# Opening modulation phase: staging of the adaptive-norm weights, evacuation of the modulation rows, and matmul order in the first input projection

A Trainium2 kernel in Tile, reviewed for correctness before it was run.

## The reference

~~~python
import math
import jax, jax.numpy as jnp
from jax import lax
import numpy as np
D_MODEL = 1024
BATCH = 1
SEQ = 512
DEPTH = 1
GRID_W = 64
CTX_LEN = 256
CHUNK = 64
EPS = 1e-6
A_HEADS = 4
A_DK = 128
A_DV = 128
A_WIDTH = A_HEADS * A_DK
B_HEADS = 4
B_DK = 128
B_DV = 128
B_WIDTH = B_HEADS * B_DV
B_CONV = 5
C_WIDTH = 512
C_GROUP = 16
C_GROUPS = C_WIDTH // C_GROUP
C_STATE = 64
N_BRANCH = 3
D_FF = 4 * D_MODEL
IN_SIZES = (A_WIDTH, A_HEADS * A_DV, 2 * A_WIDTH, A_HEADS * A_DV,
            2 * B_HEADS * B_DK + B_HEADS * B_DV, B_WIDTH, 2 * B_HEADS, 2 * B_HEADS,
            C_WIDTH, N_BRANCH * D_MODEL)
IN_SPLITS = tuple(int(s) for s in np.cumsum(IN_SIZES)[:-1])
D_IN = int(sum(IN_SIZES))
kernel_name = 'hybrid_hgrn2_gdn_s5_prefix_dit'
def _rmsnorm(x, w):
    xf = x.astype(jnp.float32)
    y = xf * lax.rsqrt(jnp.mean(xf * xf, axis=-1, keepdims=True) + EPS)
    return (y * w.astype(jnp.float32)).astype(x.dtype)
def _modulate(h, shift, scale):
    return h * (1.0 + scale) + shift
def _heads(a, n_heads):
    b, n, _ = a.shape
    return a.reshape(b, n, n_heads, -1).transpose(0, 2, 1, 3)
def _merge_heads(a):
    b, h, n, d = a.shape
    return a.transpose(0, 2, 1, 3).reshape(b, n, h * d)
def _l2norm(a):
    return a * lax.rsqrt(jnp.sum(a * a, axis=-1, keepdims=True) + EPS)
def _to_chunks(a):
    b, h, n = a.shape[:3]
    return jnp.moveaxis(a.reshape((b, h, n // CHUNK, CHUNK) + a.shape[3:]), 2, 0)
def _from_chunks(a):
    a = jnp.moveaxis(a, 0, 2)
    return a.reshape(a.shape[:2] + (-1,) + a.shape[4:])
def _gla_chunked(q, k, v, log_f, s0):
    incl = jnp.tril(jnp.ones((CHUNK, CHUNK), dtype=bool))
    def step(s, inp):
        qc, kc, vc, gc = inp
        cum = jnp.cumsum(gc, axis=2)
        diff = cum[:, :, :, None, :] - cum[:, :, None, :, :]
        decay = jnp.where(incl[:, :, None], jnp.exp(jnp.minimum(diff, 0.0)), 0.0)
        att = jnp.einsum('bhtd,bhsd,bhtsd->bhts', qc, kc, decay)
        o = (jnp.einsum('bhts,bhsv->bhtv', att, vc)
             + jnp.einsum('bhtd,bhdv->bhtv', qc * jnp.exp(cum), s))
        last = cum[:, :, -1:, :]
        s = (s * jnp.exp(last[:, :, 0, :, None])
             + jnp.einsum('bhsd,bhsv->bhdv', kc * jnp.exp(last - cum), vc))
        return s, o
    s_fin, o = lax.scan(step, s0, (_to_chunks(q), _to_chunks(k), _to_chunks(v), _to_chunks(log_f)))
    return _from_chunks(o), s_fin
def _delta_chunked(q, k, v, beta, log_a, s0):
    incl = jnp.tril(jnp.ones((CHUNK, CHUNK), dtype=bool))
    strict = jnp.tril(jnp.ones((CHUNK, CHUNK), dtype=bool), k=-1)
    eye = jnp.eye(CHUNK, dtype=jnp.float32)
    dv = v.shape[-1]
    def step(s, inp):
        qc, kc, vc, bc, gc = inp
        cum = jnp.cumsum(gc, axis=-1)
        dmask = jnp.where(incl, jnp.exp(jnp.minimum(cum[..., :, None] - cum[..., None, :], 0.0)), 0.0)
        kb = kc * bc[..., None]
        m = jnp.where(strict, -jnp.einsum('bhtd,bhsd->bhts', kb, kc) * dmask, 0.0)
        rhs = jnp.concatenate([vc * bc[..., None], kb * jnp.exp(cum)[..., None]], axis=-1)
        sol = lax.linalg.triangular_solve(eye - m, rhs, left_side=True, lower=True, unit_diagonal=True)
        u, w = sol[..., :dv], sol[..., dv:]
        v_new = u - jnp.einsum('bhtd,bhdv->bhtv', w, s)
        att = jnp.einsum('bhtd,bhsd->bhts', qc, kc) * dmask
        o = (jnp.einsum('bhtd,bhdv->bhtv', qc * jnp.exp(cum)[..., None], s)
             + jnp.einsum('bhts,bhsv->bhtv', att, v_new))
        last = cum[..., -1:]
        s = (s * jnp.exp(last)[..., None]
             + jnp.einsum('bhsd,bhsv->bhdv', kc * jnp.exp(last - cum)[..., None], v_new))
        return s, o
    s_fin, o = lax.scan(step, s0, (_to_chunks(q), _to_chunks(k), _to_chunks(v),
                                   _to_chunks(beta), _to_chunks(log_a)))
    return _from_chunks(o), s_fin
def _bidir_scan(run, ctx_f, ctx_b, lat_f, lat_b, s0):
    flip = lambda arrs: [jnp.flip(a, axis=2) for a in arrs]
    yc_f, sc_f = run(*ctx_f, s0)
    yc_b, sc_b = run(*flip(ctx_b), s0)
    yl_f, _ = run(*lat_f, sc_f)
    yl_b, _ = run(*flip(lat_b), sc_b)
    return yc_f + jnp.flip(yc_b, axis=2), yl_f + jnp.flip(yl_b, axis=2)
def _hgrn2_prepare(q, i, f2, lb):
    b, n, _ = q.shape
    qh = _heads(jax.nn.silu(q.astype(jnp.float32)), A_HEADS)
    vh = _heads(i.astype(jnp.float32), A_HEADS)
    z = jnp.moveaxis(f2.astype(jnp.float32).reshape(b, n, 2, A_WIDTH), 2, 0)
    lbb = lb[:, None, None, :]
    fval = lbb + (1.0 - lbb) * jax.nn.sigmoid(z)
    args = [(qh, _heads(1.0 - fval[d], A_HEADS), vh, _heads(jnp.log(fval[d]), A_HEADS)) for d in range(2)]
    return args[0], args[1]
def _short_conv(x, w):
    ch = x.shape[-1]
    return lax.conv_general_dilated(x, w[:, None, :].astype(x.dtype), window_strides=(1,),
                                    padding=[(B_CONV // 2, B_CONV // 2)],
                                    dimension_numbers=('NWC', 'WIO', 'NWC'), feature_group_count=ch)
def _gdn_prepare(qkv, beta2, a2, conv_w, a_log, dt_bias):
    b, n, _ = qkv.shape
    f32 = jnp.float32
    qkv = jax.nn.silu(_short_conv(qkv, conv_w)).astype(f32)
    q, k, v = jnp.split(qkv, [B_HEADS * B_DK, 2 * B_HEADS * B_DK], axis=-1)
    q = _l2norm(_heads(q, B_HEADS)) * (B_DK ** -0.5)
    k = _l2norm(_heads(k, B_HEADS))
    v = _heads(v, B_HEADS)
    beta = jax.nn.sigmoid(beta2.astype(f32)).reshape(b, n, 2, B_HEADS).transpose(2, 0, 3, 1)
    a = a2.astype(f32).reshape(b, n, 2, B_HEADS).transpose(2, 0, 3, 1)
    g = -jnp.exp(a_log.astype(f32))[:, None, :, None] * jax.nn.softplus(a + dt_bias.astype(f32)[:, None, :, None])
    return (q, k, v, beta[0], g[0]), (q, k, v, beta[1], g[1])
def _s5_discretize(lam_re, lam_im, log_dt, b_re, b_im):
    f32 = jnp.float32
    lr = jnp.minimum(lam_re.astype(f32), -1e-4)
    li = lam_im.astype(f32)
    dt = jnp.exp(log_dt.astype(f32))[:, None]
    mag = jnp.exp(lr * dt)
    ar, ai = mag * jnp.cos(li * dt), mag * jnp.sin(li * dt)
    den = lr * lr + li * li
    cr = ((ar - 1.0) * lr + ai * li) / den
    ci = (ai * lr - (ar - 1.0) * li) / den
    br, bi = b_re.astype(f32), b_im.astype(f32)
    bbr = cr[..., None] * br - ci[..., None] * bi
    bbi = cr[..., None] * bi + ci[..., None] * br
    return ar, ai, bbr, bbi
def _complex_affine_combine(e1, e2):
    a1r, a1i, b1r, b1i = e1
    a2r, a2i, b2r, b2i = e2
    return (a2r * a1r - a2i * a1i, a2r * a1i + a2i * a1r,
            a2r * b1r - a2i * b1i + b2r, a2r * b1i + a2i * b1r + b2i)
def _s5_scan(u, ar, ai, bbr, bbi, x0r, x0i):
    n = u.shape[1]
    bur = jnp.einsum('gsc,bngc->bngs', bbr, u)
    bui = jnp.einsum('gsc,bngc->bngs', bbi, u)
    bur = bur.at[:, 0].add(ar * x0r - ai * x0i)
    bui = bui.at[:, 0].add(ar * x0i + ai * x0r)
    a_r = jnp.broadcast_to(ar, (1, n) + ar.shape)
    a_i = jnp.broadcast_to(ai, (1, n) + ai.shape)
    _, _, xr, xi = lax.associative_scan(_complex_affine_combine, (a_r, a_i, bur, bui), axis=1)
    return xr, xi
def _s5_readout(xr, xi, c_re, c_im):
    f32 = jnp.float32
    y = (jnp.einsum('gcs,bngs->bngc', c_re.astype(f32), xr)
         - jnp.einsum('gcs,bngs->bngc', c_im.astype(f32), xi))
    return y.reshape(y.shape[0], y.shape[1], C_WIDTH)
def _s5_mixer(u_ctx, u_lat, rows, lam_re, lam_im, log_dt, b_re, b_im, c_re, c_im, d_skip):
    f32 = jnp.float32
    dt = u_lat.dtype
    bsz, n, _ = u_lat.shape
    uc = u_ctx.astype(f32)
    ul = u_lat.astype(f32).reshape(bsz, rows, GRID_W, C_WIDTH).transpose(0, 2, 1, 3).reshape(bsz, n, C_WIDTH)
    gc = uc.reshape(bsz, uc.shape[1], C_GROUPS, C_GROUP)
    gl = ul.reshape(bsz, n, C_GROUPS, C_GROUP)
    x0 = jnp.zeros((bsz, C_GROUPS, C_STATE), f32)
    disc_f = _s5_discretize(lam_re[0], lam_im[0], log_dt[0], b_re, b_im)
    disc_b = _s5_discretize(lam_re[1], lam_im[1], log_dt[1], b_re, b_im)
    cfr, cfi = _s5_scan(gc, *disc_f, x0, x0)
    cbr, cbi = _s5_scan(jnp.flip(gc, axis=1), *disc_b, x0, x0)
    lfr, lfi = _s5_scan(gl, *disc_f, cfr[:, -1], cfi[:, -1])
    lbr, lbi = _s5_scan(jnp.flip(gl, axis=1), *disc_b, cbr[:, -1], cbi[:, -1])
    d = d_skip.astype(f32)
    yc = (_s5_readout(cfr, cfi, c_re, c_im) + jnp.flip(_s5_readout(cbr, cbi, c_re, c_im), axis=1) + d * uc)
    yl = (_s5_readout(lfr, lfi, c_re, c_im) + jnp.flip(_s5_readout(lbr, lbi, c_re, c_im), axis=1) + d * ul)
    yl = yl.reshape(bsz, GRID_W, rows, C_WIDTH).transpose(0, 2, 1, 3).reshape(bsz, n, C_WIDTH)
    return yc.astype(dt), yl.astype(dt)
def _norm_gate(o, w, gate):
    return _merge_heads(_rmsnorm(o, w)) * jax.nn.silu(gate.astype(jnp.float32))
def _branch_merge(oa, ga, ob, zb, yc, gate_pre, hgrn_norm_w, gdn_norm_w, w_glu, w_ba, w_bb, w_bc, w_o):
    dt = gate_pre.dtype
    ya = _norm_gate(oa, hgrn_norm_w, ga).astype(dt) @ w_ba
    yb = _norm_gate(ob, gdn_norm_w, zb).astype(dt) @ w_bb
    z = jax.nn.gelu(yc)
    ycc = (z * jax.nn.sigmoid(z @ w_glu)) @ w_bc
    g_a, g_b, g_c = jnp.split(jax.nn.sigmoid(gate_pre.astype(jnp.float32)).astype(dt), N_BRANCH, axis=-1)
    return (g_a * ya + g_b * yb + g_c * ycc) @ w_o
def _sqrelu_mlp(h, w1, w2):
    return jnp.square(jax.nn.relu(h @ w1)) @ w2
def setup_inputs(seed: int = 0) -> dict:
    key = jax.random.key(seed)
    ks = iter(jax.random.split(key, 40))
    f32 = jnp.float32
    nrm = lambda shape, scale: jax.random.normal(next(ks), shape, f32) * scale
    unif = lambda shape, lo, hi: jax.random.uniform(next(ks), shape, f32, minval=lo, maxval=hi)
    d = D_MODEL
    dt_init = jnp.exp(unif((DEPTH, 2, B_HEADS), math.log(1e-3), math.log(1e-1)))
    return {
        'x': nrm((BATCH, SEQ, d), 1.0),
        'c': nrm((BATCH, d), 1.0),
        'ctx': nrm((BATCH, CTX_LEN, d), 1.0),
        'c_ctx': nrm((d,), 1.0),
        'ada_w': nrm((DEPTH, d, 6 * d), 0.5 * d ** -0.5),
        'ada_b': nrm((DEPTH, 6 * d), 0.02),
        'norm1_w': 1.0 + nrm((DEPTH, d), 0.02),
        'w_in': nrm((DEPTH, d, D_IN), d ** -0.5),
        'hgrn_lb_logits': nrm((DEPTH, 2, A_WIDTH), 0.5),
        'hgrn_norm_w': 1.0 + nrm((DEPTH, A_DV), 0.02),
        'gdn_conv_w': nrm((DEPTH, B_CONV, 2 * B_HEADS * B_DK + B_HEADS * B_DV), B_CONV ** -0.5),
        'gdn_a_log': jnp.log(unif((DEPTH, 2, B_HEADS), 1.0, 16.0)),
        'gdn_dt_bias': dt_init + jnp.log(-jnp.expm1(-dt_init)),
        'gdn_norm_w': 1.0 + nrm((DEPTH, B_DV), 0.02),
        's5_lam_re': -0.5 + nrm((DEPTH, 2, C_GROUPS, C_STATE), 0.01),
        's5_lam_im': jnp.pi * jnp.arange(C_STATE, dtype=f32) + nrm((DEPTH, 2, C_GROUPS, C_STATE), 0.01),
        's5_log_dt': unif((DEPTH, 2, C_GROUPS), math.log(1e-3), math.log(1e-1)),
        's5_b_re': nrm((DEPTH, C_GROUPS, C_STATE, C_GROUP), (2 * C_GROUP) ** -0.5),
        's5_b_im': nrm((DEPTH, C_GROUPS, C_STATE, C_GROUP), (2 * C_GROUP) ** -0.5),
        's5_c_re': nrm((DEPTH, C_GROUPS, C_GROUP, C_STATE), C_STATE ** -0.5),
        's5_c_im': nrm((DEPTH, C_GROUPS, C_GROUP, C_STATE), C_STATE ** -0.5),
        's5_d': nrm((DEPTH, C_WIDTH), 1.0),
        's5_w_glu': nrm((DEPTH, C_WIDTH, C_WIDTH), C_WIDTH ** -0.5),
        'w_branch_a': nrm((DEPTH, A_HEADS * A_DV, d), (A_HEADS * A_DV) ** -0.5),
        'w_branch_b': nrm((DEPTH, B_WIDTH, d), B_WIDTH ** -0.5),
        'w_branch_c': nrm((DEPTH, C_WIDTH, d), C_WIDTH ** -0.5),
        'w_out': nrm((DEPTH, d, d), d ** -0.5),
        'norm2_w': 1.0 + nrm((DEPTH, d), 0.02),
        'w_ff1': nrm((DEPTH, d, D_FF), d ** -0.5),
        'w_ff2': nrm((DEPTH, D_FF, d), D_FF ** -0.5),
        'final_norm_w': 1.0 + nrm((d,), 0.02),
    }
def reference(x, c, ctx, c_ctx, ada_w, ada_b, norm1_w, w_in, hgrn_lb_logits, hgrn_norm_w,
              gdn_conv_w, gdn_a_log, gdn_dt_bias, gdn_norm_w,
              s5_lam_re, s5_lam_im, s5_log_dt, s5_b_re, s5_b_im, s5_c_re, s5_c_im, s5_d, s5_w_glu,
              w_branch_a, w_branch_b, w_branch_c, w_out, norm2_w, w_ff1, w_ff2, final_norm_w):
    bsz, n, _ = x.shape
    rows = n // GRID_W
    lb_all = jnp.cumsum(jax.nn.softmax(hgrn_lb_logits.astype(jnp.float32), axis=0), axis=0)
    lb_all = lb_all - lb_all[0]
    s0_a = jnp.zeros((bsz, A_HEADS, A_DK, A_DV), jnp.float32)
    s0_b = jnp.zeros((bsz, B_HEADS, B_DK, B_DV), jnp.float32)
    xl, xc = x, ctx
    for l in range(DEPTH):
        last = l == DEPTH - 1
        ml = [m[:, None, :] for m in jnp.split(jax.nn.silu(c) @ ada_w[l] + ada_b[l], 6, axis=-1)]
        mc = jnp.split(jax.nn.silu(c_ctx) @ ada_w[l] + ada_b[l], 6, axis=-1)
        pl = jnp.split(_modulate(_rmsnorm(xl, norm1_w[l]), ml[0], ml[1]) @ w_in[l], IN_SPLITS, axis=-1)
        pc = jnp.split(_modulate(_rmsnorm(xc, norm1_w[l]), mc[0], mc[1]) @ w_in[l], IN_SPLITS, axis=-1)
        a_cf, a_cb = _hgrn2_prepare(pc[0], pc[1], pc[2], lb_all[l])
        a_lf, a_lb = _hgrn2_prepare(pl[0], pl[1], pl[2], lb_all[l])
        oa_c, oa_l = _bidir_scan(_gla_chunked, a_cf, a_cb, a_lf, a_lb, s0_a)
        b_cf, b_cb = _gdn_prepare(pc[4], pc[6], pc[7], gdn_conv_w[l], gdn_a_log[l], gdn_dt_bias[l])
        b_lf, b_lb = _gdn_prepare(pl[4], pl[6], pl[7], gdn_conv_w[l], gdn_a_log[l], gdn_dt_bias[l])
        ob_c, ob_l = _bidir_scan(_delta_chunked, b_cf, b_cb, b_lf, b_lb, s0_b)
        yc_c, yc_l = _s5_mixer(pc[8], pl[8], rows, s5_lam_re[l], s5_lam_im[l], s5_log_dt[l],
                               s5_b_re[l], s5_b_im[l], s5_c_re[l], s5_c_im[l], s5_d[l])
        br = (hgrn_norm_w[l], gdn_norm_w[l], s5_w_glu[l], w_branch_a[l], w_branch_b[l], w_branch_c[l], w_out[l])
        xl = xl + ml[2] * _branch_merge(oa_l, pl[3], ob_l, pl[5], yc_l, pl[9], *br)
        xl = xl + ml[5] * _sqrelu_mlp(_modulate(_rmsnorm(xl, norm2_w[l]), ml[3], ml[4]), w_ff1[l], w_ff2[l])
        if not last:
            xc = xc + mc[2] * _branch_merge(oa_c, pc[3], ob_c, pc[5], yc_c, pc[9], *br)
            xc = xc + mc[5] * _sqrelu_mlp(_modulate(_rmsnorm(xc, norm2_w[l]), mc[3], mc[4]), w_ff1[l], w_ff2[l])
    return _rmsnorm(xl, final_norm_w)
_first_inputs = setup_inputs
def setup_inputs(seed=0):
    import zlib
    import numpy as np
    out = dict(_first_inputs(seed))
    spreads = {}
    factors = {}
    for name, (base, spread) in spreads.items():
        noise = np.random.default_rng([zlib.crc32(name.encode()), seed]).standard_normal(out[name].shape)
        drawn = base * np.exp(spread * noise) if base else spread * noise
        out[name] = __import__('jax').numpy.asarray(drawn.astype(out[name].dtype))
    for name, factor in factors.items():
        out[name] = (out[name] * factor).astype(out[name].dtype)
    return out
_narrow_inputs = setup_inputs
def setup_inputs(seed=0):
    out = dict(_narrow_inputs(seed))
    wider = {'ctx': 4.69,
     'c_ctx': 9.05,
     'norm1_w': 12.0,
     'hgrn_norm_w': 12.0,
     'gdn_a_log': 3.06,
     'gdn_norm_w': 12.0,
     's5_lam_re': 12.0,
     's5_lam_im': 6.06,
     's5_log_dt': 7.17,
     's5_b_re': 8.61,
     's5_b_im': 7.94,
     's5_c_re': 8.64,
     's5_c_im': 8.23,
     'norm2_w': 7.92,
     'final_norm_w': 3.1}
    for name, times in wider.items():
        mean = out[name].mean()
        out[name] = (mean + times * (out[name] - mean)).astype(out[name].dtype)
    return out
_drawn_inputs = setup_inputs
def setup_inputs(seed=0):
    import zlib
    import numpy as np
    out = dict(_drawn_inputs(seed))
    spreads = {}
    factors = {}
    for name, (base, spread) in spreads.items():
        noise = np.random.default_rng([zlib.crc32(name.encode()), seed]).standard_normal(out[name].shape)
        drawn = base * np.exp(spread * noise) if base else spread * noise
        out[name] = __import__('jax').numpy.asarray(drawn.astype(out[name].dtype))
    for name, factor in factors.items():
        out[name] = (out[name] * factor).astype(out[name].dtype)
    return out
~~~

## The kernel before

This version passed the check below.

Parts that the change does not touch are left out, as marked.

~~~python
import math
from contextlib import ExitStack, contextmanager
from fractions import Fraction
from itertools import chain
import concourse.bass as bass
import concourse.tile as tile
from concourse import mybir
from concourse._compat import with_exitstack
FT = mybir.dt.float32
FR = mybir.dt.float32r
BF = mybir.dt.bfloat16
I32 = mybir.dt.int32
I16 = mybir.dt.int16
AF = mybir.ActivationFunctionType
OP = mybir.AluOpType
MAGIC = 12582912.0
LOW = ((0, 1), (0, 4), (0, 6), (0, 7), (1, 3), (1, 4), (1, 6))
SPREAD = (5, 7)
TURN = (0, 3, 5, 6, 8, 10)
SPREAD_IN = (0, 1, 4, 5, 6)
EPS = 1e-6
Q_A, V_A, F_A, G_A, QKV_B, Z_B, BA_B, U_C, GATES = 0, 512, 1024, 2048, 2560, 4096, 4608, 4624, 5136
def ap(t, off, dims):
    return bass.AP(tensor=t.tensor, offset=t.offset + off, ap=[list(t.ap[0])] + [list(d) for d in dims])
class K:
    SBUF = {"s4": 8, "s2": 12, "sv": 1, "sp": 1, "nt": 2, "sc": 1, "hc": 2, "pst": 3, "fg": 3}
# ... lines 27 to 30 left out
    def t(self, tag, shape, dt=FT, bufs=None):
        self.n += 1
        pool = self.near if tag in ("hc", "fg") else self.pool
        return pool.tile(shape, dt, name=f"{tag}_{self.n}", tag=tag, bufs=bufs or self.SBUF[tag])
    def p(self, tag, shape):
        self.n += 1
        return self.ps.tile(shape, FT, name=f"{tag}_{self.n}", tag=tag,
                            bufs={"pj": 3, "tr": 2, "mm": 2, "att": 1}[tag])
    def d(self, name, shape, dt=FT):
        return self.dr.tile(shape, dt, name=name, tag=name)
# ... lines 41 to 148 left out
class Stream:
    def __init__(self, K, pool):
        self.K, self.pool = K, pool
    def tile(self, shape):
        self.K.n += 1
        return self.pool.tile(shape, FT, name=f"raw_{self.K.n}", tag="raw", bufs=3)
    def raw(self, src, shape):
        w = self.tile(shape)
        self.K.dma(w, src)
        return w
    def split(self, w, engine=None):
        K = self.K
        K.n += 1
        hi = self.pool.tile(list(w.shape), FR, name=f"hi_{K.n}", tag="hi", bufs=2)
        lo = self.pool.tile(list(w.shape), FR, name=f"lo_{K.n}", tag="lo", bufs=2)
        K.nc.scalar.activation(hi, w, AF.Copy)
        (engine or K.nc.vector).tensor_tensor(lo, w, hi.bitcast(FT), op=OP.subtract)
        return hi, lo
    def load(self, w, col, nk, m=128, row=0):
        src = w[row:row + 128 * nk, col:col + m].rearrange("(k p) m -> p k m", p=128)
        return self.split(self.raw(src, [128, nk, m]))
def split_act(K, hi, lo, x, scale=None, engine=None):
# ... lines 171 to 173 left out
    else:
        K.nc.scalar.activation(hi, x, AF.Copy, scale=scale)
        K.nc.vector.scalar_tensor_tensor(lo, x, scale, hi.bitcast(FT), op0=OP.mult, op1=OP.subtract)
def mm3(nc, out, wh, wl, xh, xl, start, stop):
    nc.tensor.matmul(out, wh, xh, start=start, stop=False)
    nc.tensor.matmul(out, wh, xl, start=False, stop=False)
    nc.tensor.matmul(out, wl, xh, start=False, stop=stop)
class S5:
    G = 32
    def __init__(self, K):
        self.K = K
    def load(self, lam, b, c):
        K, G = self.K, self.G
# ... lines 187 to 194 left out
    def params(self):
        K, G = self.K, self.G
# ... lines 197 to 248 left out
    def spread(self, e, x, p, g0, n, negate, o):
        K = self.K
# ... lines 251 to 264 left out
    def state_in(self):
        K, G = self.K, self.G
        nc = K.nc
        V = self.V = K.t("sv", [128, 2, G, 96])
# ... lines 269 to 271 left out
        for g0 in range(0, G, n):
            if g0 % m == 0:
                U = K.t("s4", [128, m, 96])
# ... lines 275 to 304 left out
    def load_c(self, o):
        K, G = self.K, self.G
# ... lines 307 to 319 left out
    def taps(self):
# ... lines 321 to 323 left out
        A, O = (K.t("nt", [128, 2048]) for _ in range(2))
# ... lines 325 to 352 left out
    def outputs(self):
# ... lines 354 to 375 left out
        for g0 in range(0, G, n):
            if g0 % m == 0:
                T = K.t("s4", [128, m, 128])
                K.dma(T, self.taken(self.dk[g0 // m], 0, 16, 128))
                U = K.t("s2", [128, m, 64])
                K.dma(U, self.taken(self.du[g0 // m], 32, 96, 64))
                Y = K.t("s2", [128, m, 64])
# ... lines 383 to 393 left out
class HG:
    N = 512
# ... lines 396 to 398 left out
    def context(self):
        K, FC = self.K, self.FC
# ... lines 401 to 426 left out
    def levels(self):
        K, q, F, N = self.K, self.q, self.F, self.N
        nc, v = K.nc, K.nc.vector
        Q = self.Q = K.t("s4", [128, 2, N])
        Y = self.Y = K.t("s4", [128, 2, N])
        v.tensor_tensor(Q, q[:, None].to_broadcast([128, 2, N]), F, op=OP.mult)
        v.tensor_scalar(ap(Y, N, [[-N, 2], [1, N]]), F, -1.0, 1.0, op0=OP.mult, op1=OP.add)
        A = self.A = K.t("s2", [128, 4, 128])
# ... lines 435 to 437 left out
        for lev in range(8):
            pa = K.p("att", [128, 4, 128])
            for c in range(4):
                rhs = ap(Q, 128 * c, [[2 * m, 64 // m], [N + m, 2], [1, m]]) if m else q[:, 128 * c:128 * c + 128]
                nc.tensor.matmul(pa[:, c], kd[:, 128 * c:128 * c + 128], rhs, start=True, stop=True)
            if m:
                v.copy_predicated(A, K.level[lev - 1].bitcast(I16)[:, None, :].to_broadcast([128, 4, 128]), pa)
# ... lines 445 to 447 left out
                v.tensor_tensor(yv, yv, ap(tot, ts + 1, [[2, nb], [-ts - 1, 2], [0, m]]), op=OP.mult)
                t2 = K.t(f"ht{m}" if m > 1 else "s2", [128, 2, nb], bufs=None if m == 1 else 1 if m < 64 else 2)
                v.tensor_tensor(t2, ap(tot, 0, [[ts, 2], [2, nb]]), ap(tot, 1, [[ts, 2], [2, nb]]), op=OP.mult)
                tot, ts = t2, nb
# ... lines 452 to 460 left out
    def states(self):
        K = self.K
# ... lines 463 to 472 left out
        for i in range(3):
            ps = K.p("mm", [128, 2, 128])
            s = K.t("hs", [128, 2, 128], bufs=5)
            for d in range(2):
                c = i if d else 3 - i
                nc.tensor.matmul(ps[:, d], kt[d][:, c], self.V[:, 2 + c], start=True, stop=True)
                v.scalar_tensor_tensor(s[:, d], self.S[d, i], self.tot[:, d, c:c + 1], ps[:, d], op0=OP.mult, op1=OP.add)
                self.S[d, i + 1] = s[:, d]
            yield
    def out(self, norm_w, gate, dst):
        K = self.K
        nc, v = K.nc, K.nc.vector
        po = K.p("mm", [128, 4, 128])
        for c in range(4):
            t = slice(128 * c, 128 * c + 128)
            nc.tensor.matmul(po[:, c], self.A[:, c], self.V[:, 2 + c], start=True, stop=False)
            nc.tensor.matmul(po[:, c], self.Q[:, 0, t], self.S[0, 3 - c], start=False, stop=False)
            nc.tensor.matmul(po[:, c], self.Q[:, 1, t], self.S[1, c], start=False, stop=True)
        yield
        o = K.t("s2", [128, 4, 128])
# ... lines 493 to 501 left out
def norm_heads(K, out, po, nq):
    nc, v = K.nc, K.nc.vector
    s = K.t("nh", [128, 5, 4], bufs=3)
    for i in range(4):
        nc.scalar.activation(out[:, i], po[:, i], AF.Square, accum_out=s[:, 0, i:i + 1])
# ... lines 507 to 517 left out
class GDScalars:
    def __init__(self, K, ba, a_log, dt_bias):
# ... lines 520 to 524 left out
        for c in range(6):
            nc.tensor.transpose(pt[:, c], ba[:, 128 * c:128 * c + 128], K.ident[:16, :16])
        par = K.t("par", [128, 2, 8], bufs=1)
        K.dma(par[:, 0], a_log.rearrange("(o d) h -> o (d h)", o=1).to_broadcast([128, 8]))
        K.dma(par[:, 1], dt_bias.rearrange("(o d) h -> o (d h)", o=1).to_broadcast([128, 8]))
# ... lines 530 to 555 left out
        v.tensor_copy(gg[:, 1], gd[:, 1])
        pc = K.p("tr", [128, 2, 24])
        for d, m in enumerate((K.upper, K.lower)):
            nc.tensor.matmul(pc[:, d], m, e[:, 24 * d:24 * d + 24], start=True, stop=True)
            v.tensor_copy(cv[:, d], pc[:, d].rearrange("p (c h) -> p c h", c=6))
        pr = K.p("tr", [48, 128])
        v.tensor_copy(z.rearrange("p (k c h) -> p k c h", k=4, c=6), cum.rearrange("p (c k h) -> p k c h", c=6, k=4))
        nc.tensor.transpose(pr, z, K.ident)
        row = K.t("s2", [48, 128])
        nc.scalar.activation(row, pr, AF.Copy)
        self.drow = K.d("gdrow", [4, 6, 256])
        K.dma(self.drow.rearrange("k c (h t) -> (k c h) t", h=2), row)
        s.drop("x", "g", "e", "z", "z2", "a")
class GD:
    def __init__(self, K, sc, p):
# ... lines 571 to 581 left out
        self.vtc, self.ktc = (b.rearrange("p (c h d) -> p c h d", c=2, h=2) for b in base[5:7])
        self.sm = K.t("gsm", [128, 244], bufs=2)
        self.sk = self.sm[:, 0:12].rearrange("p (c h) -> p c h", c=6)
        self.sq = self.sm[:, 12:20].rearrange("p (c h) -> p c h", c=4)
# ... lines 586 to 597 left out
    def tokens(self):
        K, sc = self.K, self.sc
        nc, v = K.nc, K.nc.vector
        sq = lambda x, out: nc.scalar.activation(K.t("gj", [128, 128], BF, bufs=2), x, AF.Square, accum_out=out)
        for c in range(0, 6, 2):
            pt = K.p("tr", [128, 2, 2, 128])
# ... lines 604 to 636 left out
    def rows(self, tag, c):
        K = self.K
        R = K.t(tag, [128, 2, 4, 128])
# ... lines 640 to 647 left out
    def units(self, x, c):
        u = self.K.t("gu", [128, 2, 2, 2], bufs=4)
        for d in range(2):
            self.K.nc.vector.tensor_copy(u[:, d], self.two(x[:, c[0], d], x[:, c[1], d]))
        return u.rearrange("p d c h -> p d (c h)")
    def decays(self, c):
        K = self.K
        nc, v = K.nc, K.nc.vector
        R = self.rows("s4", c)
        cum = self.units(self.cum, c)
        el, la = K.t("gu", [128, 2, 4], bufs=4), K.t("gu", [128, 2, 4], bufs=4)
        for d, t in ((0, 127), (1, 0)):
            v.tensor_tensor(el[:, d], R[:, d, :, t], cum[:, d], op=OP.subtract)
# ... lines 661 to 667 left out
        D = self.D[c] = K.t("s2", [128, 4, 128])
        v.tensor_tensor(D, R[:, 0], R[:, 1], op=OP.min)
        nc.scalar.activation(D, D, AF.Exp)
    def batch(self, c):
        K = self.K
        nc, v = K.nc, K.nc.vector
        lat = c[0] >= 2
        D, bk = self.D.pop(c), self.units(self.bk, c)
        if lat:
            pq = K.p("att", [128, 4, 128])
            for i in range(2):
                for h in range(2):
                    nc.tensor.matmul(pq[:, 2 * i + h], self.kT(c[i])[:, h],
                                     self.qT[:, h, 128 * (c[i] - 2):128 * (c[i] - 1)], start=True, stop=True)
            a = self.a[c] = K.t("s2", [128, 4, 128])
            v.scalar_tensor_tensor(a, D, 1.0, pq, op0=OP.min, op1=OP.mult)
            yield
        pg = K.p("mm", [128, 4, 128])
        for i in range(2):
            for h in range(2):
                nc.tensor.matmul(pg[:, 2 * i + h], self.kT(c[i])[:, h], self.kT(c[i])[:, h], start=True, stop=True)
        nb = K.t("gu", [128, 2, 4], bufs=4)
        v.tensor_scalar(nb[:, 0], bk[:, 1], -1.0, None, op0=OP.mult)
        v.tensor_tensor(nb[:, 1], bk[:, 1], bk[:, 0], op=OP.subtract)
        C = K.t("s2", [128, 4, 128])
# ... lines 693 to 699 left out
        M = self.M[c] = self.keep[:, len(self.M)]
        nc.scalar.activation(M, pm, AF.Copy)
        X = self.X[c] = K.t("s4", [128, 2, 4, 128])
# ... lines 703 to 708 left out
    def invert(self, c, j):
# ... lines 710 to 722 left out
        for u in range(4):
            nc.tensor.matmul(pq[:, u], M[:, u], ap(X, 128 * u, [[2 * m, 64 // m], [n + m, 2], [1, m]]),
                             start=True, stop=True)
        if m > 32:
            nc.scalar.activation(zt, pz, AF.Copy)
# ... lines 728 to 731 left out
        for u in range(4):
            nc.tensor.matmul(py[:, u], zt[:, u], q[:, u], start=True, stop=True)
        v.tensor_tensor(wv, wv, py.rearrange("p u (b x m) -> p (u b) x m", x=2, m=m), op=OP.add)
        yield
# ... lines 736 to 740 left out
    def ahead(self, ch, final):
        K = self.K
# ... lines 743 to 747 left out
    def step(self, i, ch, ke):
        K = self.K
        nc, v = K.nc, K.nc.vector
        c = (min(ch), max(ch))
        X = self.X[c]
        unit = lambda z, h: 2 * (z == c[1]) + h
        S = self.S.get(i)
        vt = self.two(self.vt(ch[0]), self.vt(ch[1]))
        if S is not None:
            pk = K.p("mm", [128, 2, 2, 128])
            for d in range(2):
                for h in range(2):
                    nc.tensor.matmul(pk[:, d, h], self.kT(ch[d])[:, h], S[:, d, h], start=True, stop=True)
            r = K.t("s2", [128, 2, 2, 128])
            for d in range(2):
# ... lines 763 to 769 left out
        for d in range(2):
            for h in range(2):
                nc.tensor.matmul(py[:, d, h], X[:, 1 - d, unit(ch[d], h)], r[:, d, h], start=True, stop=True)
        if i >= 0:
            u = self.w[i] = self.W[:, i]
# ... lines 775 to 780 left out
        N = self.S[i + 1] = self.SS[:, i + 1] if i >= -1 else K.t("s2", [128, 2, 2, 128])
        if S is not None:
            v.tensor_tensor(N, S, self.wide(self.last, ch), op=OP.mult)
        ps = K.p("mm", [128, 2, 2, 128])
        for d in range(2):
            for h in range(2):
                nc.tensor.matmul(ps[:, d, h], ke[:, d, h], u[:, d, h], start=True, stop=True)
        if S is not None:
            v.tensor_tensor(N, N, ps, op=OP.add)
        else:
            v.tensor_copy(N, ps)
        yield
    def run(self, norm_w, gate, dst):
        K = self.K
# ... lines 795 to 813 left out
        order = [(0, 1), (1, 0)] + [(2 + i, 5 - i) for i in range(4)]
        nxt = self.ahead(order[0], False)
        y = None
        for i in range(-2, 4):
# ... lines 818 to 827 left out
    def out(self, c, norm_w, gate, y):
        K = self.K
        nc, v = K.nc, K.nc.vector
        R = self.rows("s4", c)
# ... lines 832 to 841 left out
        for i in range(2):
            step = (c[i] - 2, 5 - c[i])
            for h in range(2):
                u = 2 * i + h
                for d in range(2):
                    nc.tensor.matmul(po[:, u], R[:, d, u], self.S[step[d]][:, d, h], start=d == 0, stop=False)
                    nc.tensor.matmul(po[:, u], at[:, d, u], self.w[step[d]][:, d, h], start=False, stop=d == 1)
        yield
        nq = K.t("gu", [128, 4], bufs=4)
        v.tensor_copy(nq.rearrange("p (c h) -> p c h", c=2), self.two(self.nq[:, c[0] - 2], self.nq[:, c[1] - 2]))
        o = K.t("s2", [128, 4, 128])
        norm_heads(K, o, po, nq)
        yield
        pt = K.p("tr", [128, 4, 128])
        for u in range(4):
            nc.tensor.transpose(pt[:, u], o[:, u], K.ident)
        for i in range(2):
            t = slice(128 * (c[i] - 2), 128 * (c[i] - 1))
            v.scalar_tensor_tensor(y[:, :, t], pt[:, 2 * i:2 * i + 2], norm_w, gate[:, :, t], op0=OP.mult, op1=OP.mult)
        yield
@with_exitstack
def hybrid_block(ctx, tc, x, cc, xc, ada_w, columns, w_in, a_log, dt_bias, lam, s5_b, s5_c, w_glu, w_ba, w_bb, w_bc,
                 w_out, w_ff1, w_ff2, final_w, out):
    nc = tc.nc
    v = nc.vector
    E = ctx.enter_context
    consts = E(tc.tile_pool(name="consts", bufs=1))
    wpool = E(tc.tile_pool(name="weights", bufs=1))
    hpool = E(tc.tile_pool(name="h", bufs=1))
    psum = E(tc.tile_pool(name="psum", bufs=1, space=bass.MemoryType.PSUM))
    dram = E(tc.tile_pool(name="dram", bufs=1, space=bass.MemoryType.DRAM))
    k = K(tc, psum, dram)
    k.near = E(tc.tile_pool(name="near", bufs=1))
    phase1 = ExitStack()
    k.pool = phase1.enter_context(tc.tile_pool(name="mixers", bufs=1))
    W = Stream(k, wpool)
    cs = consts.tile([128, 8, 2], FT, name="cs")
    k.dma(cs, cc)
    s5 = S5(k)
    s5.load(lam, s5_b, s5_c)
    cols = consts.tile([128, 138], FT, name="cols")
    k.dma(cols, columns)
    at, o = {}, 0
    for name, n in (("ada_b", 48), ("n1", 8), ("n2", 8), ("lb", 8), ("hgn", 1), ("conv", 60), ("gdn", 1), ("d", 4)):
        at[name] = cols[:, o:o + n]
        o += n
    aw = [k.t(n, [128, 2, 1024]) for n in ("hc", "hc", "nt", "nt")]
    aw = [t[:, i] for t in aw for i in range(t.shape[1])]
    xt = [k.t("s4", [128, 1024]) for _ in range(6)]
    todo = [(xt[i], xc[128 * i:128 * i + 128] if i < 2 else x[128 * i - 256:128 * i - 128]) for i in (2, 3, 4, 5, 0, 1)]
    for i in range(16):
        j, kt = divmod(i, 8)
        if i == len(aw):
            aw.append(W.tile([128, 1024]))
        k.dma(aw[i], ada_w[128 * kt:128 * kt + 128, 1024 * j:1024 * j + 1024])
        if i in TURN:
            k.dma(*todo.pop(0))
    k.ident = consts.tile([128, 128], FT, name="ident")
    k.upper = consts.tile([128, 128], FT, name="upper")
    k.lower = consts.tile([128, 128], FT, name="lower")
    k.one = consts.tile([128, 1], FT, name="one")
    v.memset(k.one, 1.0)
    jp = k.t("s2", [128, 128], I32)
    jx = k.t("s2", [128, 128], I32)
    jt = k.t("s2", [128, 128])
    nc.gpsimd.iota(jp, pattern=[[1, 128]], base=0, channel_multiplier=-1)
    for t, op in ((k.ident, OP.is_equal), (k.upper, OP.is_ge), (k.lower, OP.is_le)):
        v.tensor_scalar(t, jp, 0.0, None, op0=op)
    nc.gpsimd.iota(jp, pattern=[[0, 128]], base=0, channel_multiplier=1)
    nc.gpsimd.iota(jx, pattern=[[1, 128]], base=0, channel_multiplier=0)
    v.tensor_tensor(jx, jx, jp, op=OP.bitwise_xor)
    k.level = []
    for j in range(7):
        t = consts.tile([128, 128], BF, name=f"level{j}")
        v.tensor_scalar(jt, jx, float(1 << j), None, op0=OP.is_ge)
        v.tensor_scalar(t, jx, float(2 << j), None, op0=OP.is_lt)
        v.tensor_tensor(t, t, jt, op=OP.mult)
        k.level.append(t)
    th = consts.tile([128, 8, 2], FT, name="th")
    nc.scalar.activation(th, cs, AF.Tanh, scale=0.5)
    v.scalar_tensor_tensor(cs, th, 1.0, cs, op0=OP.add, op1=OP.mult)
    v.tensor_scalar(cs, cs, 0.5, None, op0=OP.mult)
    hh, hl = (hpool.tile([128, 8, 512], FR, name=n, tag="h", bufs=2) for n in ("hh", "hl"))
    ch, cl = (k.t("hc", [128, 8, 256], FR) for _ in range(2))
    xn = k.t("sv", [128, 6144])
    xl, xc_ = (xn[:, o:o + 8 * n].rearrange("p (b t) -> p b t", b=8) for o, n in ((0, 512), (4096, 256)))
    st = consts.tile([128, 4, 6], FT, name="st")
    for o, n in ((2, 4), (0, 2)):
        for i in range(o, o + n):
            nc.scalar.activation(k.t("s2", [128, 1024], BF), xt[i], AF.Square, accum_out=st[:, 0, i:i + 1])
        s = slice(o, o + n)
        v.tensor_scalar(st[:, 1, s], st[:, 0, s], 1.0 / 1024, EPS, op0=OP.mult, op1=OP.add)
        rsqrt(v, st[:, 2, s], st[:, 1, s], st[:, 3, s])
        for i in range(o, o + n):
            v.tensor_scalar(xt[i], xt[i], st[:, 2, i:i + 1], None, op0=OP.mult)
    mod = consts.tile([128, 2, 8, 2], FT, name="mod")
    for j in range(2):
        ps = [k.p("pj", [2, 512]) for _ in range(2)]
        for kt in range(8):
            for h in range(2):
                nc.tensor.matmul(ps[h], cs[:, kt, :], aw[8 * j + kt][:, 512 * h:512 * h + 512],
                                 start=kt == 0, stop=kt == 7)
        pt = k.p("tr", [128, 8, 2])
        for h in range(2):
            row = k.t("pst", [2, 512])
            nc.scalar.activation(row, ps[h], AF.Copy)
            for b in range(4):
                nc.tensor.transpose(pt[:, 4 * h + b], row[:, 128 * b:128 * b + 128], k.ident[:2, :2])
        v.tensor_tensor(mod[:, j], pt, at["ada_b"][:, 8 * j:8 * j + 8, None].to_broadcast([128, 8, 2]), op=OP.add)
        if not j:
            for o, n, d in ((2, 4, xl), (0, 2, xc_)):
                for b in range(8):
                    pt = k.p("mm" if b % 2 else "tr", [128, n, 128])
                    for t in range(n):
                        nc.tensor.transpose(pt[:, t], xt[o + t][:, 128 * b:128 * b + 128], k.ident)
                    nc.scalar.activation(d[:, b], pt.rearrange("p a b -> p (a b)"), AF.Copy)
    v.scalar_tensor_tensor(mod[:, 1], mod[:, 1], 1.0, at["n1"][:, :, None].to_broadcast([128, 8, 2]), op0=OP.add, op1=OP.mult)
    for i, x_, dh, dl in ((0, xl, hh, hl), (1, xc_, ch, cl)):
        for b in range(8):
            y = k.t("pst", [128, dh.shape[-1]])
            sc, sh = mod[:, 1, b, i:i + 1], mod[:, 0, b, i:i + 1]
            nc.scalar.activation(dh[:, b], x_[:, b], AF.Identity, scale=sc, bias=sh)
            v.tensor_scalar(y, x_[:, b], sc, sh, op0=OP.mult, op1=OP.add)
            (nc.gpsimd if (i, b) in LOW else v).tensor_tensor(dl[:, b], y, dh[:, b].bitcast(FT), op=OP.subtract)
    s5.params()
    lb = consts.tile([128, 3, 8], FT, name="lb")
    nc.scalar.activation(lb[:, 0], at["lb"], AF.Copy)
    v.tensor_tensor(lb[:, 1], lb[:, 0], lb[:, 0], op=OP.subtract)
    nc.scalar.activation(lb[:, 1], lb[:, 1], AF.Exp)
    v.reciprocal(lb[:, 2], lb[:, 1])
    v.tensor_tensor(lb[:, 1], lb[:, 1], lb[:, 2], op=OP.mult)
    v.tensor_tensor(lb[:, 0], lb[:, 1], lb[:, 1], op=OP.subtract)
    v.tensor_scalar(lb[:, 1], lb[:, 0], -0.5, 0.5, op0=OP.mult, op1=OP.add)
    v.tensor_scalar(lb[:, 2], lb[:, 0], 0.5, 0.5, op0=OP.mult, op1=OP.add)
    def project(col, lat=True, con=True, m=128):
        wh, wl = W.load(w_in, col, 8, m)
        res = []
        for on, n, xh, xl in ((lat, 512, hh, hl), (con, 256, ch, cl)):
            if not on:
                continue
            p = k.p("pj", [m, n])
            for kt in range(8):
                mm3(nc, p, wh[:, kt], wl[:, kt], xh[:, kt], xl[:, kt], kt == 0, kt == 7)
            res.append(p)
        return res if len(res) > 1 else res[0]
    mod2 = consts.tile([128, 4, 8], FT, name="mod2")
    drow = k.d("drow", [2, 1024])
    def ada_rest(j, acc, fetch, engine):
        kt = 0
        while kt < 8:
            two = fetch()
            n = two.shape[1]
            k.dma(two, ada_w[128 * kt:128 * (kt + n), 1024 * j:1024 * j + 1024].rearrange("(x p) m -> p x m", p=128))
            for i in range(n):
                w, c = two[:, i], cs[:, kt + i, 0:1]
                if not kt + i:
                    nc.scalar.activation(acc, w, AF.Copy, scale=c)
                elif engine is v:
                    v.scalar_tensor_tensor(acc, w, c, acc, op0=OP.mult, op1=OP.add)
                else:
                    nc.scalar.activation(w, w, AF.Copy, scale=c)
                    engine.tensor_tensor(acc, acc, w, op=OP.add)
            kt += n
            if kt % 2 == 0:
                yield
        yield
        m = mod2[:, j - 2]
        p = k.p("att", [128, 8])
        for b in range(8):
            nc.tensor.matmul(p[:, b:b + 1], acc[:, 128 * b:128 * b + 128], k.one, start=True, stop=True)
        v.tensor_tensor(m, p, at["ada_b"][:, 8 * j:8 * j + 8], op=OP.add)
        if j == 4:
            v.scalar_tensor_tensor(m, m, 1.0, at["n2"], op0=OP.add, op1=OP.mult)
            v.tensor_scalar(m, m, -1.0 / 256, None, op0=OP.mult)
        if j in (2, 5):
            if j == 2:
                v.tensor_scalar(m, m, 0.5, None, op0=OP.mult)
            p = k.p("att", [8, 128])
            nc.tensor.transpose(p, m, k.ident)
            r = consts.tile([8, 128], FT, name=f"r{j}")
            nc.scalar.activation(r, p, AF.Copy)
            k.dma(drow[j // 3].rearrange("(b n) -> b n", b=8), r)
        yield
    def ada_gates():
        done = iter(())
        for j in (2, 3, 4):
            g = ada_rest(j, k.t("s4", [128, 1024]), lambda: k.t("nt", [128, 2, 1024]), v)
            for i in range(4):
                next(g)
                if i == 1:
                    for _ in done:
                        pass
                yield
            done = g
        yield done
    def silu2(out, p, x=None):
        t = k.t("pst", [128, p.shape[-1]])
        nc.scalar.activation(t, p, AF.Tanh, scale=0.5)
        v.scalar_tensor_tensor(out, t, 1.0, p, op0=OP.add, op1=OP.mult)
    for b in range(4):
        pl, pc = project(U_C + 128 * b)
        u = k.t("s4", [128, 8, 96])
        nc.scalar.activation(u[:, :, 32:96], pl.rearrange("p (r w) -> p r w", r=8), AF.Copy)
        nc.scalar.activation(u[:, :, 0:32], pc.rearrange("p (w r) -> p r w", r=8), AF.Copy)
        k.dma(s5.du[b].rearrange("c g x -> g c x"), u.rearrange("p a b -> p (a b)"))
        k.dma(s5.dul[128 * b:128 * b + 128].rearrange("p (r w) -> p r w", r=8), u[:, :, 32:96])
    ada = ada_gates()
    for _ in s5.state_in():
        next(ada)
    s5.scan()
    for last_sums in ada:
        pass
    dn = {n: [k.d(f"n{n}{h}", [128, 512]) for h in range(4)] for n in "abc"}
    def hgrn2_in(h):
        F, FC = k.t("s4", [128, 2, 512]), k.t("s2", [128, 2, 256])
        for d in range(2):
            pl, pc = project(F_A + 512 * (1 - d) + 128 * h)
            z = 4 * d + h
            for o, p in ((F[:, d], pl), (FC[:, d], pc)):
                nc.scalar.activation(o, p, AF.Tanh, scale=0.5)
                v.tensor_scalar(o, o, lb[:, 1, z:z + 1], lb[:, 2, z:z + 1], op0=OP.mult, op1=OP.add)
            yield
        V = k.t("s4", [128, 6, 128])
        pl, pc = project(V_A + 128 * h)
        for p, n, c0 in ((pc, 2, 0), (pl, 4, 2)):
            y = k.t("pst", [128, n, 128])
            nc.scalar.activation(y.rearrange("p a b -> p (a b)"), p, AF.Copy)
            pt = k.p("tr", [128, n, 128])
            for t in range(n):
                nc.tensor.transpose(pt[:, t], y[:, t], k.ident)
            nc.scalar.activation(V[:, c0:c0 + n], pt, AF.Copy)
        yield
        q = k.t("s2", [128, 512])
        silu2(q, project(Q_A + 128 * h, con=False))
        yield
        g = k.t("s2", [128, 512])
        silu2(g, project(G_A + 128 * h, con=False))
        heads[h] = HG(k, q, F, FC, V), g
        yield
    def hgrn2(h):
        a, g = heads.pop(h)
        yield from a.context()
        yield from a.levels()
        yield from a.states()
        yield from a.out(at["hgn"], g, dn["a"][h])
    heads = {}
# ... lines 1088 to 1102 left out
    def scalars_in():
        ba = k.t("s4", [16, 768])
        pl, pc = project(BA_B, m=16)
        nc.scalar.activation(ba[:, 0:256], pc, AF.Copy)
        nc.scalar.activation(ba[:, 256:768], pl, AF.Copy)
        heads["scalars"] = GDScalars(k, ba, a_log, dt_bias)
        yield
    dkv = [[k.d(f"kv{p}{i}", [128, 512]) for i in range(2)] for p in range(2)]
    def context(p):
        a, b = k.t("s2", [128, 2, 256]), k.t("s2", [128, 2, 2, 128])
        for h in range(2):
            z = 2 * p + h
            silu2(a[:, h], conv(project(QKV_B + 512 + 128 * z, lat=False), 4 + z))
            yield
            y = conv(project(QKV_B + 1024 + 128 * z, lat=False), 8 + z)
            t = k.t("pst", [128, 256])
            silu2(t, y)
# ... lines 1120 to 1125 left out
    def glu():
        zh, zl, zs = [], [], []
        for b in range(4):
# ... lines 1129 to 1137 left out
            v.scalar_tensor_tensor(y, t, 1.0, y, op0=OP.add, op1=OP.mult)
            zs.append(y)
            z = k.t("s4", [128, 2, 512], FR)
            split_act(k, z[:, 0], z[:, 1], y)
            zh.append(z[:, 0])
            zl.append(z[:, 1])
        yield
        for b in range(4):
            wh, wl = W.load(w_glu, 128 * b, 4)
            p = k.p("pj", [128, 512])
            for kt in range(4):
                mm3(nc, p, wh[:, kt], wl[:, kt], zh[kt], zl[kt], kt == 0, kt == 3)
            t = k.t("fg", [128, 512])
            nc.scalar.activation(t, p, AF.Tanh, scale=0.25)
# ... lines 1152 to 1157 left out
    def gate(n, b, to=None):
        g = k.t("fg", [128, 512])
        nc.scalar.activation(g, project(GATES + 1024 * n + 128 * b, con=False), AF.Tanh, scale=0.5)
        if to is None:
            k.dma(dg[n][b], g)
# ... lines 1163 to 1167 left out
    def branch(n, w, ready, scale=None, prev=None, last=None):
# ... lines 1169 to 1178 left out
        for b in range(8):
# ... lines 1180 to 1182 left out
            else:
                g = gate(i, b, False)
            wh, wl = W.load(w, 128 * b, 4)
            p = k.p("pj", [128, 512])
            for kt in range(4):
                mm3(nc, p, wh[:, kt], wl[:, kt], s[0][:, kt], s[1][:, kt], kt == 0, kt == 3)
            v.scalar_tensor_tensor(g, g, 1.0, p, op0=OP.add, op1=OP.mult)
            if prev is not None:
# ... lines 1191 to 1195 left out
    def pair_in(p):
# ... lines 1197 to 1199 left out
        for h in range(2):
            z = 2 * p + h
            silu2(m.kTl[:, h], conv(project(QKV_B + 512 + 128 * z, con=False), 4 + z))
            yield
            silu2(m.qT[:, h], conv(project(QKV_B + 128 * z, con=False), z))
            yield
            y = conv(project(QKV_B + 1024 + 128 * z, con=False), 8 + z)
            t = k.t("pst", [128, 512])
            silu2(t, y)
            to_tokens(m.vtl[:, :, h], t, 4)
            yield
    def pair(p):
        def z():
            g = k.t("s4", [128, 2, 512])
            for h in range(2):
                silu2(g[:, h], project(Z_B + 128 * (2 * p + h), con=False))
            return g
        yield from heads.pop(p).run(at["gdn"], z, dn["b"][2 * p:2 * p + 2])
# ... lines 1218 to 1248 left out
    k.pool = E(tc.tile_pool(name="channel", bufs=1))
    k.SBUF = {"x1": 4, "act": 16, "row": 2, "xn": 2, "t2": 3, "h2": 1, "fg": 3, "hc": 2}
    def row(src):
        t = k.t("row", [128, 1024])
        k.dma(t, src.rearrange("(o n) -> o n", o=1).to_broadcast([128, 1024]))
        return t
    gh, gl = (hpool.tile([128, 8, 512], FR, name=n, tag="h", bufs=2) for n in ("gh", "gl"))
    def resident(w, r0, n, room, engine=None):
        res = []
        for kt in range(n):
# ... lines 1259 to 1261 left out
            split_act(k, hi, lo, t, engine=engine)
            res.append((hi, lo))
        return res
    wo, first = [], [[k.p(n, [128, 512]) for _ in range(2)] for n in ("tr", "mm")]
    x1 = []
    def project_out(p, i, h, kt):
        s, w = slice(128 * i, 128 * i + 128), slice(512 * h, 512 * h + 512)
        mm3(nc, p, gh[:, kt, s], gl[:, kt, s], wo[kt][0][:, w], wo[kt][1][:, w], kt == 0, kt == 7)
    def merged(b, g):
        split_act(k, gh[:, b], gl[:, b], g)
        if b:
            for i in range(2):
                for h in range(2):
                    project_out(first[i][h], i, h, b - 1)
    for b, _ in enumerate(branch("b", w_bb, range(8), prev=mg[1], last=merged)):
        wo += resident(w_out, 128 * b, 1, lambda shape: k.t("xn", shape), nc.gpsimd)
        if b >= 4:
            i = b - 4
            x1.append(k.t("x1", [128, 1024]))
            with k.queued(nc.sync):
                k.dma(x1[i], x[128 * i:128 * i + 128])
    for i in range(2):
        for h in range(2):
            project_out(first[i][h], i, h, 7)
    G2 = row(drow[0])
    def gated(i, h, p, G):
        s = slice(512 * h, 512 * h + 512)
# ... lines 1289 to 1306 left out
    st2 = consts.tile([128, 4, 5], FT, name="st2")
    for i in range(4):
        s = slice(128 * i, 128 * i + 128)
        for h in range(2):
            if i < 2:
                p = first[i][h]
            else:
                p = k.p("pj", [128, 512])
# ... lines 1315 to 1332 left out
    last_ada = ada_rest(5, k.t("xn", [128, 1024]), lambda: W.tile([128, 1, 1024]), nc.gpsimd)
    st3 = consts.tile([128, 4, 5], FT, name="st3")
    banks = ("pj", "pj", "pj", "att", "mm", "mm", "tr", "tr")
    for half in range(2):
        acts = []
        pre = []
        if not half:
            for f in range(2):
                pre.append((W.load(w_ff1, 128 * f, 8), k.p("pj", [128, 512])))
            for s in (slice(0, 256), slice(256, 512)):
                for (wh, wl), p in pre:
                    for kt in range(8):
                        mm3(nc, p[:, s], wh[:, kt], wl[:, kt], hh[:, kt, s], hl[kt // 4][:, kt % 4, s], kt == 0, kt == 7)
        for f in range(16):
            if not half and 4 <= f < 10:
                next(last_ada)
            if not half and f == 12:
                G5 = row(drow[1])
            if half and not f:
                fw = row(final_w)
                nc.gpsimd.tensor_scalar(fw, fw, -1.0 / 256, None, op0=OP.mult)
            if f < len(pre):
                p = pre[f][1]
            else:
                wh, wl = W.load(w_ff1, 2048 * half + 128 * f, 8)
                p = k.p("pj", [128, 512])
                for kt in range(8):
                    mm3(nc, p, wh[:, kt], wl[:, kt], hh[:, kt], hl[kt // 4][:, kt % 4], kt == 0, kt == 7)
            r = k.t("t2", [128, 512])
            nc.scalar.activation(r, p, AF.Relu)
# ... lines 1363 to 1365 left out
            split_act(k, a[:, 0], a[:, 1], y)
            acts.append(a)
        ps = [k.p(n, [128, 512]) for n in banks]
        last = 4 if half else 0
        def ff2(kt, i, wh, wl, halves=(0, 1)):
            for h in halves:
                a, s, w = acts[kt], slice(128 * i, 128 * i + 128), slice(512 * h, 512 * h + 512)
                mm3(nc, ps[2 * i + h], a[:, 0, s], a[:, 1, s], wh[:, w], wl[:, w], kt == 0, kt == 15)
        for kt in range(16 - last):
            r0 = 2048 * half + 128 * kt
            wh, wl = W.split(W.raw(w_ff2[r0:r0 + 128, :], [128, 1024]))
            for i in range(4):
                ff2(kt, i, wh, wl)
        wr = resident(w_ff2, 4096 - 128 * last, last, W.tile)
        for i in range(4):
            for h in range(2):
                for kt in range(16 - last, 16):
                    ff2(kt, i, *wr[kt - 16 + last], (h,))
                gated(i, h, ps[2 * i + h], G5)
            if half:
                t, r = norm(st3, i)
# ... lines 1387 to 1394 left out
def _layout(i):
# ... lines 1396 to 1412 left out
    both = lambda a, order: np.tile(a.transpose(order).reshape(64, 512), (2, 1))
# ... lines 1414 to 1426 left out
def kernel(**inputs):
    import concourse.bacc as bacc
    from concourse.bass_utils import run_bass_kernel_spmd as run
    nc = bacc.Bacc("TRN2", target_bir_lowering=False, num_devices=1)
    arrays, args = {}, []
    for name, a in _layout(inputs).items():
        arrays[f"in_{name}"] = a
        args.append(nc.dram_tensor(f"in_{name}", a.shape, mybir.dt.from_np(a.dtype), kind="ExternalInput").ap())
    args.append(nc.dram_tensor("out", (512, 1024), FT, kind="ExternalOutput").ap())
# ... lines 1436 to 1440 left out
~~~

## The change

The change shortens the start of the kernel. The second eight blocks of `ada_w` are loaded into the two `h` slots, which are idle until `hh` and `hl` are written, so these loads no longer queue for three `raw` slots and the first `w_in` block can arrive earlier. The two rows of each modulation product are copied out of PSUM by the scalar and vector engines side by side. The first projection runs every matmul that reads the high half of the activations before those that read the low half, so TensorE can start while the low half is still being computed.

~~~diff
--- before.py
+++ after.py
@@ -885,15 +885,14 @@
     for name, n in (("ada_b", 48), ("n1", 8), ("n2", 8), ("lb", 8), ("hgn", 1), ("conv", 60), ("gdn", 1), ("d", 4)):
         at[name] = cols[:, o:o + n]
         o += n
     aw = [k.t(n, [128, 2, 1024]) for n in ("hc", "hc", "nt", "nt")]
+    aw += [hpool.tile([128, 4, 1024], FT, name=f"aw{i}", tag="h", bufs=2) for i in range(2)]
     aw = [t[:, i] for t in aw for i in range(t.shape[1])]
     xt = [k.t("s4", [128, 1024]) for _ in range(6)]
     todo = [(xt[i], xc[128 * i:128 * i + 128] if i < 2 else x[128 * i - 256:128 * i - 128]) for i in (2, 3, 4, 5, 0, 1)]
     for i in range(16):
         j, kt = divmod(i, 8)
-        if i == len(aw):
-            aw.append(W.tile([128, 1024]))
         k.dma(aw[i], ada_w[128 * kt:128 * kt + 128, 1024 * j:1024 * j + 1024])
         if i in TURN:
             k.dma(*todo.pop(0))
     k.ident = consts.tile([128, 128], FT, name="ident")
@@ -943,9 +942,12 @@
                                  start=kt == 0, stop=kt == 7)
         pt = k.p("tr", [128, 8, 2])
         for h in range(2):
             row = k.t("pst", [2, 512])
-            nc.scalar.activation(row, ps[h], AF.Copy)
+            if h:
+                v.tensor_copy(row, ps[h])
+            else:
+                nc.scalar.activation(row, ps[h], AF.Copy)
             for b in range(4):
                 nc.tensor.transpose(pt[:, 4 * h + b], row[:, 128 * b:128 * b + 128], k.ident[:2, :2])
         v.tensor_tensor(mod[:, j], pt, at["ada_b"][:, 8 * j:8 * j + 8, None].to_broadcast([128, 8, 2]), op=OP.add)
         if not j:
@@ -972,17 +974,24 @@
     v.tensor_tensor(lb[:, 1], lb[:, 1], lb[:, 2], op=OP.mult)
     v.tensor_tensor(lb[:, 0], lb[:, 1], lb[:, 1], op=OP.subtract)
     v.tensor_scalar(lb[:, 1], lb[:, 0], -0.5, 0.5, op0=OP.mult, op1=OP.add)
     v.tensor_scalar(lb[:, 2], lb[:, 0], 0.5, 0.5, op0=OP.mult, op1=OP.add)
-    def project(col, lat=True, con=True, m=128):
+    def project(col, lat=True, con=True, m=128, first=False):
         wh, wl = W.load(w_in, col, 8, m)
         res = []
         for on, n, xh, xl in ((lat, 512, hh, hl), (con, 256, ch, cl)):
             if not on:
                 continue
             p = k.p("pj", [m, n])
-            for kt in range(8):
-                mm3(nc, p, wh[:, kt], wl[:, kt], xh[:, kt], xl[:, kt], kt == 0, kt == 7)
+            if first:
+                for kt in range(8):
+                    nc.tensor.matmul(p, wh[:, kt], xh[:, kt], start=kt == 0, stop=False)
+                    nc.tensor.matmul(p, wl[:, kt], xh[:, kt], start=False, stop=False)
+                for kt in range(8):
+                    nc.tensor.matmul(p, wh[:, kt], xl[:, kt], start=False, stop=kt == 7)
+            else:
+                for kt in range(8):
+                    mm3(nc, p, wh[:, kt], wl[:, kt], xh[:, kt], xl[:, kt], kt == 0, kt == 7)
             res.append(p)
         return res if len(res) > 1 else res[0]
     mod2 = consts.tile([128, 4, 8], FT, name="mod2")
     drow = k.d("drow", [2, 1024])
@@ -1038,9 +1047,9 @@
         t = k.t("pst", [128, p.shape[-1]])
         nc.scalar.activation(t, p, AF.Tanh, scale=0.5)
         v.scalar_tensor_tensor(out, t, 1.0, p, op0=OP.add, op1=OP.mult)
     for b in range(4):
-        pl, pc = project(U_C + 128 * b)
+        pl, pc = project(U_C + 128 * b, first=b == 0)
         u = k.t("s4", [128, 8, 96])
         nc.scalar.activation(u[:, :, 32:96], pl.rearrange("p (r w) -> p r w", r=8), AF.Copy)
         nc.scalar.activation(u[:, :, 0:32], pc.rearrange("p (w r) -> p r w", r=8), AF.Copy)
         k.dma(s5.du[b].rearrange("c g x -> g c x"), u.rearrange("p a b -> p (a b)"))
~~~

## The check

The check is the build for the chip, then a run in the instruction-level simulator with its race detector on. The run must end, and the outputs must be finite and agree with the reference within bounds. The ways it can end:

A. it passes
B. a data race: two accesses to the same memory (SBUF, PSUM or DRAM) that nothing orders, a PSUM bank conflict among them
C. a semaphore race: a wait that different increments can meet, or an increment or clear that is not ordered with a wait and can change what the wait sees
D. deadlock or hang: instructions wait on each other for ever, whether the build finds the cycle, the simulator stops, or the run times out
E. NaN or inf turns up in an output or on the way
F. wrong values: finite, but they differ from the reference by more than the check allows
G. a read of memory that was never written or still holds another tile's data, or an access out of bounds
H. the build refuses the kernel: no space, an operand or instruction that the hardware rules do not allow, or a check of the builder such as low-precision accumulation
I. the chip stops the program with an error

## The review, before the run

**Slots of tag `h` (highest risk).** Four tiles now share two slots early on: `aw0`, `aw1`, then `hh`, `hl`; `gh` and `gl` follow much later.
- Size: `[128, 4, 1024]` fp32 is 16384 bytes per partition, and `[128, 8, 512]` float32r is also 16384. The pool does not grow, and `bufs=2` is the same at each call.
- Count: the `hc` and `nt` tiles give 4 × 2 = 8 slices and the new tiles give 2 × 4 = 8. That makes 16, so `aw[i]` for `i` in 0..15 and `aw[8 * j + kt]` stay in range, and the removed append is not needed.
- Order of first writes: `aw0` at `i == 8`, `aw1` at `i == 12`, `hh` and `hl` only in the modulate loop after both trips of `for j in range(2)`.
- Cycle: the first write of `hh` must wait for release of `aw0`, whose last readers are the `j == 1` matmuls. Those need `cs`, the DMAs and two `pj` banks, none of which needs `hh` or `hl`. The write of `hh` itself reads `mod[:, 1]`, which those matmuls produce. The chain runs one way.
- Calling `hpool.tile` for `hh` before `aw0` has been read is harmless, since a slot is taken at first write. `ch, cl` already follow the same pattern over the `hc` tiles holding `aw[0..3]`, in the version that passed.
- Stale data: every `hh[:, b]` and `hl[:, b]` for `b` in 0..7 is written before projection reads it. Each `aw` slice is filled by its own 128 × 1024 DMA and read over the same range.

**`raw` slots.** `W.tile([128, 1024])` no longer consumes eight turns of the three-slot tag. Its size stays 4 KB, because `W.load` with eight blocks of 128 columns needs the same. Earlier prefetch of `w_in` only removes waits.

**Row evacuation.** `v.tensor_copy(row, ps[h])` copies fp32 PSUM to fp32 SBUF with shape `[2, 512]` on both sides.
- `ps[0]` and `ps[1]` each fill a 2 KB bank per partition, so ScalarE and VectorE read different banks. The Trainium skill, page "PSUM — Partial Sum Buffer", makes bank and quadrant the collision unit.
- Each transpose depends on its own `row`, and tag `pst` has three slots. The later vector add into `mod[:, j]` depends on `pt`, so VectorE's order holds no cycle.

**First projection.** For `first=b == 0`, each of `pl` and `pc` receives 16 matmuls with `xh`, then 8 with `xl`, which is 24 as in eight calls of `mm3`.
- `start=kt == 0` sits only on the first `wh`/`xh` matmul; the `wl` matmul has `start=False`. `stop=kt == 7` appears only in the second loop, on the last matmul of the group.
- The products are the same three: `wh·xh`, `wl·xh`, `wh·xl`. Only the order of fp32 sums changes, for one 128-column block of U_C.
- The same PSUM skill page says a second starting matmul would clear the bank's written bits. No other group opens in this bank, since each `p` is its own full-bank `pj` tile (the 256-column one is padded to a bank).
- Writes to one `p` are ordered by its dependency chain. Matmuls of `pl` and `pc` may interleave without harm.
- `wh` lives a little longer in its two-deep tag, `wl` does not. The block after the next waits for them, and they do not wait for it.
- The parameter `first` is local to `project`; the later list named `first` does not affect it. Other callers use the default branch, which is unchanged.

**DMA and semaphores.** The number of DMAs and their order in the code are unchanged. There are no hand-written semaphores in the edited lines; slot waits are generated from the tile accesses.

**Least trust.** The hand-over of the `h` slots from `aw0`/`aw1` to `hh`/`hl` deserves the least trust, because a late reader of `aw` would deadlock or corrupt. The only readers shown are the matmuls in the `j` loop, all traced before the first write of `hh`.

A 94%, B 1%, C 0.5%, D 1.5%, E 0.5%, F 1%, G 0.5%, H 1%, I 0%.

Forecast: A.

## The result

The version passed the check. It also gave the right result on a Trainium2 chip.

## Which parts matter

Each of these was run through the same check:

- the change without its part at lines 889 to 889 (from `aw = [t[:, i] for t in aw for i in range(t.shape[1])]`) of the kernel before: was refused by the build ("IndexError: list index out of range /   line 1445, in kernel: hybrid_block(tc, *args) /   line 894, in hybrid_block: k.dma(aw[i], ada_w[128 * kt:128 * kt + 128, 1024 * j:1024 * j + 1024])")
- the change without its part at lines 894 to 895 (from `if i == len(aw):`) of the kernel before: passed the check
- the change without its part at lines 983 to 984 (from `for kt in range(8):`) of the kernel before: passed the check

## Why

**The index range is settled by a run.** The tags `hc` and `nt` give four tiles of two blocks, 8 slices. The added line gives two tiles of four blocks, 8 more. Slices 0 to 15 then cover `aw[i]` for 16 trips and `aw[8 * j + kt]` up to 15.

Without the added line, the build stopped with "IndexError: list index out of range" at `k.dma(aw[i], ...)`, because only 8 slices exist once the append is gone. With the append kept beside the added line, the check passed: `len(aw)` is 16 and `i` never exceeds 15, so `if i == len(aw):` cannot be true.

**The `h` slots change hands along a data chain.** Tag `h` has `bufs=2`. `aw0` and `aw1` fill both slots, and `hh` and `hl` must take them over. In code order the holders come first: the last readers of `aw0` and `aw1` are the matmuls of the trip `j == 1`. The waiters come after.

- `hh` is first written by `nc.scalar.activation(dh[:, b], x_[:, b], AF.Identity, scale=sc, bias=sh)`. Its `sc` comes from `mod[:, 1]`, which is built from `pt`, the rows and both `ps` tiles of that same trip.
- `hl` is first written by the subtraction that reads `dh[:, b].bitcast(FT)`, so it follows `hh`.

Both first writes therefore already need every matmul that reads `aw[8]` to `aw[15]`. The slot wait adds nothing that could close a cycle.

A slip would have been to give `hh` its first write inside `if not j:`, for example as the target of the transposed activations. That write would wait for readers one trip later in the code, and a deadlock would be the danger unless those readers could be moved ahead of it (not run).

**Size.** 4 × 1024 × 4 and 8 × 512 × 4 are both 16384 bytes per partition, so the slot does not grow. A fifth block in each staging tile would have enlarged both slots by 4096 bytes (not run; whether that would still fit is not shown).

**The accumulation group in `project`.** With `first` true, each `p` receives 16 matmuls with `xh` and then 8 with `xl`, the same 24 products as eight calls of `mm3`. `start=kt == 0` stands on one matmul only, the first. `stop=kt == 7` stands only in the second loop.

Had the `wl` matmul or the second loop also carried `start=kt == 0`, it would have cleared the bank's written bits, and the output would have replaced the partial sum (not run). The Trainium skill, page "PSUM — Partial Sum Buffer", describes that rule.

The run without this reordering also passed. Both orders are right within the bounds, so the reordering is not needed for the values.

**The row copies.** `v.tensor_copy(row, ps[h])` moves fp32 to fp32 with equal shapes. Each `ps` tile of 512 fp32 columns fills a whole bank, so the two engines read different banks. Each transpose reads the `row` it depends on. No run isolates this part; it is present in every passing run of the changed kernel.

**Not settled.** No timing is shown, so whether any of the three parts shortens the start is open. The helper `k.dma` is left out above, so which queue carries each load cannot be read. The sum order differs for one block of columns, and the size of that difference was not printed.

## On a chip

The version also gave the right result on a Trainium2 chip, so little is left open about its values there. One hazard on silicon is two engines reading one PSUM bank and quadrant at once, which the Trainium skill's PSUM page says raises an error and mostly gives wrong data; the code keeps the two row copies in separate banks. Speed on the chip rests on nothing shown.

## The review in hindsight

The forecast was right. The deciding step was "The write of `hh` itself reads `mod[:, 1]`, which those matmuls produce", which turns the slot wait into one the data already demands. The count of 16 slices was also right: the passing version has no append, so its list reaches index 15, and the build without the added line failed with an IndexError. The run with the append kept also passed; that agrees with the append being dead code, but the count shows it, since a shorter list would have been filled up by the append.

Two flaws are real but small. The chain was worked out for `hh` only; `hl` takes the other slot and needed its own line, which is the read of `dh[:, b].bitcast(FT)`. The closing remark that a late reader of `aw` "would deadlock or corrupt" is too wide: a slot's release depends on all accessors of the tile, so a late reader would make the new writer wait, and the danger is a deadlock rather than corruption.

## What to carry to other kernels

When idle slots of a long-lived tag are lent to early staging tiles, list the last readers of each staging tile and the first write of each later owner. Check for every slot whether that first write already needs the results of all those readers as data; a reader whose result it does not need is where the slot wait may close a cycle. When an accumulation group is reordered, count the products, check that within the group no matmul after the first carries the start flag, and check that no other group is open in the same bank and quadrant. When a list stops being extended in a loop, count its length against the loop's range, as the refused build here shows.
